# A change to a kernel

A Trainium2 kernel in Tile. Each change is traced through the code before it is run; then its result is given, and at the end why.

## The inputs

From the reference program:

~~~python
D_MODEL = 2048
BATCH = 1
SEQ = 256
DEPTH = 1
MLSTM_HEADS = 4
MLSTM_QK_DIM = 256
MLSTM_V_DIM = 512
MLSTM_QK_WIDTH = MLSTM_HEADS * MLSTM_QK_DIM
MLSTM_WIDTH = MLSTM_HEADS * MLSTM_V_DIM
CHUNK = 64
N_GATE_COLS = 4 * MLSTM_HEADS
LRU_WIDTH = D_MODEL
LRU_BLOCKS = 16
LRU_BLOCK_DIM = LRU_WIDTH // LRU_BLOCKS
LRU_C = 8.0
CONV_W = 4
CONV_LEFT = 2
N_DIR = 2
NORM_EPS = 1e-6
N_IN = 2 * MLSTM_QK_WIDTH + 3 * MLSTM_WIDTH + N_GATE_COLS + 2 * LRU_WIDTH + 2 * D_MODEL
kernel_name = "hybrid_mlstm_rglru_gated_parallel_encoder"
_drawn_inputs = setup_inputs
def setup_inputs(seed: int = 0) -> dict:
    key = jax.random.key(seed)
    ks = jax.random.split(key, 16)
    f32 = jnp.float32
    nrm = lambda k, shape, scale: jax.random.normal(k, shape, f32) * scale
    x = jax.random.normal(ks[0], (BATCH, SEQ, D_MODEL), f32)
    norm_g = 1.0 + nrm(ks[1], (DEPTH, D_MODEL), 0.02)
    w_in = nrm(ks[2], (DEPTH, D_MODEL, N_IN), D_MODEL ** -0.5)
    i_bias = nrm(ks[3], (DEPTH, 2 * MLSTM_HEADS), 0.1)
    f_bias = 3.0 + 3.0 * jax.random.uniform(ks[4], (DEPTH, 2 * MLSTM_HEADS), f32)
    b_if = jnp.concatenate([i_bias, f_bias], axis=-1)
    head_g = 1.0 + nrm(ks[5], (DEPTH, MLSTM_WIDTH), 0.02)
    conv_w = nrm(ks[6], (DEPTH, CONV_W, LRU_WIDTH), CONV_W ** -0.5)
    conv_b = nrm(ks[7], (DEPTH, LRU_WIDTH), 0.02)
    w_rg = nrm(ks[8], (DEPTH, N_DIR, 2, LRU_BLOCKS, LRU_BLOCK_DIM, LRU_BLOCK_DIM), LRU_BLOCK_DIM ** -0.5)
    b_rg = nrm(ks[9], (DEPTH, N_DIR, 2, LRU_WIDTH), 0.02)
    u = jax.random.uniform(ks[10], (DEPTH, N_DIR, LRU_WIDTH), f32, 0.9, 0.999)
    lru_lambda = jnp.log(u) - jnp.log1p(-u)
    w_branch_a = nrm(ks[11], (DEPTH, MLSTM_WIDTH, D_MODEL), MLSTM_WIDTH ** -0.5)
    w_branch_b = nrm(ks[12], (DEPTH, LRU_WIDTH, D_MODEL), LRU_WIDTH ** -0.5)
    w_out = nrm(ks[13], (DEPTH, D_MODEL, D_MODEL), D_MODEL ** -0.5)
    final_g = 1.0 + nrm(ks[14], (D_MODEL,), 0.02)
    return {"x": x, "norm_g": norm_g, "w_in": w_in, "b_if": b_if, "head_g": head_g,
            "conv_w": conv_w, "conv_b": conv_b, "w_rg": w_rg, "b_rg": b_rg,
            "lru_lambda": lru_lambda, "w_branch_a": w_branch_a, "w_branch_b": w_branch_b,
            "w_out": w_out, "final_g": final_g}
def setup_inputs(seed=0):
    import zlib
    import numpy as np
    out = dict(_drawn_inputs(seed))
    spreads = {}
    factors = {'norm_g': 4.261, 'head_g': 8.0, 'b_rg': 8.0, 'final_g': 2.783}
    for name, (base, spread) in spreads.items():
        noise = np.random.default_rng([zlib.crc32(name.encode()), seed]).standard_normal(out[name].shape)
        drawn = base * np.exp(spread * noise) if base else spread * noise
        out[name] = __import__('jax').numpy.asarray(drawn.astype(out[name].dtype))
    for name, factor in factors.items():
        out[name] = (out[name] * factor).astype(out[name].dtype)
    return out
~~~

## The kernel

This version passes the check below. Parts that the changes do not touch are left out, as marked.

~~~python
from contextlib import ExitStack
import numpy as np
import concourse.bass as bass
import concourse.tile as tile
from concourse import mybir
from concourse.masks import make_identity
from concourse._compat import with_exitstack
F32 = mybir.dt.float32
F32R = mybir.dt.float32r
AF = mybir.ActivationFunctionType
ALU = mybir.AluOpType
ACT = mybir.EngineType.Activation
P = 128
S = 256
D = 2048
KT = D // P
NB = 512
KC = 2
HP = 10000000
NH = 4
EPS = 1e-6
NEG = -1e30
S_WB, S_GB, S_GA, S_WA = [((0, 2, 4), (0, 2, 4))] * 4
S_OZ = (((4, 0), (2, 4)), ((4,), (1,)), ((4, 0), (2, 5)), ((4,), (0,)))
S_V = (((4,), (4,)), ((4,), (4,)))
S_WO = (0, 2, 4)
L_WB, L_GB, L_GA, L_WA = ((0, 2, 4), (0, 2, 4)), ((0, 2, 4), (0, 2, 4)), ((0, 2, 4), (0, 2, 4)), ((0, 2, 4), (1, 3, 5))
L_WO = (0, 2, 4)
H_FORMS = (4, 0)
PLAN = (dict(V=('c0', 'c1', 'c2', 'c3', '', 'g0', 'g1', '', '', '', 'g2 g3',),
             O=('', '', 'e0 e1', '', '', '', 'r1', 'r0 s0',),
             X=('s1 m0', 'm1 f0', '', '', 'h f1',)),
        dict(O=('c0', '', 'c1 c2 g0', '', '', '', '', 'c3 g1 g2', '', 'g3', '', 'e0',),
             X=('m0', 'e1 r0 m1', '', 'r1', 's1 f0', 's0 f1', '', 'h',)))
FIRST = ('', '', 'y0', '', '', 'y1',)
PK_NORM, PK_HEAD, PK_CB, PK_CW, PK_BRG, PK_LAM = 0, 1, 2, 3, 7, 11
BLK_Q, BLK_K, BLK_V, BLK_O, BLK_Z, BLK_XB, BLK_ZB, BLK_GA, BLK_GB = 0, 2, 4, 8, 12, 16, 20, 24, 28
def f(ap):
    return ap.bitcast(F32)
@with_exitstack
def hybrid_encoder(ctx: ExitStack, tc: tile.TileContext, x, xt, pk, bif, fg, wg, wi, wr, wa, wb, wo, out):
    nc = tc.nc
    pe, act, dve, pool, sp = nc.tensor, nc.scalar, nc.vector, nc.gpsimd, nc.sync
    cst = ctx.enter_context(tc.tile_pool(name="cst", bufs=1))
    slot = ctx.enter_context(tc.tile_pool(name="slot", bufs=1))
    wp = ctx.enter_context(tc.tile_pool(name="wp", bufs=1))
    hp = ctx.enter_context(tc.tile_pool(name="hp", bufs=1))
    pacc = ctx.enter_context(tc.tile_pool(name="pacc", bufs=2, space=bass.MemoryType.PSUM))
    paux = ctx.enter_context(tc.tile_pool(name="paux", bufs=1, space=bass.MemoryType.PSUM))
    uid = [0]
    def name(n):
        uid[0] += 1
        return f"{n}_{uid[0]}"
    def ct(shape, n, dt=F32):
        return cst.tile(shape, dt, tag=n, name=n)
    def sl(tag, dt=F32, cols=4096):
        return slot.tile([P, cols], dt, tag=tag, name=name("s" + tag))
    auxn = [0]
    def aux(i=None):
        if i is None:
            i = auxn[0] % 4
            auxn[0] += 1
        return paux.tile([P, NB], F32, tag=f"aux{i}", name=name("aux"))
    def acc_pair():
        t = pacc.tile([P, 2 * NB], F32, tag="acc", name=name("acc"))
        return [t[:, :NB], t[:, NB:]], t
    def urgent():
        uid[0] += 1
        return tc.high_priority(offset=HP - 30 * uid[0])
    class Cols:
        def __init__(self, tiles, width):
            self.tiles, self.width = tiles, width
        def __call__(self, a, b):
            i = a // self.width
            return self.tiles[i][:, a - i * self.width:b - i * self.width]
    queue, lanes = [], []
    last_dma, last_copy, last_sub = [None], [None], [None]
    def tick():
        if queue:
            c = queue.pop(0)
            if c is not None:
                c()
        for lane in lanes:
            for c in lane.pop(0) if lane else ():
                c()
    def drain_to(fn):
        while fn in queue:
            tick()
    def drain():
        while queue or any(lanes):
            tick()
        lanes.clear()
    first_dma = [None]
    def load_chunk(src, dst=None, tag="w", bufs=4, parts=1, between=()):
        with urgent():
            raw = wp.tile([P, KC * NB], F32, tag="raw", name=name("raw"), bufs=6)
            if dst is None:
                hi = wp.tile([P, KC * NB], F32R, tag=tag + "hi", name=name(tag + "hi"), bufs=bufs)
                lo = wp.tile([P, KC * NB], F32R, tag=tag + "lo", name=name(tag + "lo"), bufs=bufs)
            else:
                hi, lo = dst
            w = KC * NB // parts
            for i in range(parts):
                r = slice(i * w, (i + 1) * w)
                last_dma[0] = (act if between and i == 0 else sp).dma_start(raw[:, r], src[:, r]).ins
                if i == 0:
                    first_dma[0] = last_dma[0]
            for i in range(parts):
                r = slice(i * w, (i + 1) * w)
                if i < len(between):
                    between[i]()
                last_copy[0] = act.copy(hi[:, r], raw[:, r]).ins
                last_sub[0] = dve.tensor_sub(lo[:, r], raw[:, r], f(hi[:, r])).ins
        return hi, lo
    def block_nat(src, xhi, xlo):
        ps, _ = acc_pair()
        for kq in range(KT // KC):
            tick()
            hi, lo = load_chunk(src[kq])
            for kk in range(KC):
                k = kq * KC + kk
                wh, wl = hi[:, kk * NB:(kk + 1) * NB], lo[:, kk * NB:(kk + 1) * NB]
                for tb in range(2):
                    o = k * S + tb * P
                    a, b = xhi(o, o + P), xlo(o, o + P)
                    pe.matmul(ps[tb], a, wh, start=(k == 0), stop=False)
                    pe.matmul(ps[tb], a, wl, start=False, stop=False)
                    pe.matmul(ps[tb], b, wh, start=False, stop=(k == KT - 1))
        return ps
    def four(v):
        return v.rearrange("p (a b) -> p a b", b=S)
    def pair(src, xhi, xlo, forms, kqs, dst, b11, epilogue, sums=None, places=None, calm=False):
        aps = []
        accs = [acc_pair()[1] for _ in range(2)]
        banks = [[v[:, :NB], v[:, NB:]] for v in accs]
        began = set()
        places = places or kqs
        rest = [kq for kq in range(KT // KC) if kq not in kqs]
        seq = [kqs[places.index(i)] if i in places else rest.pop(0) for i in range(KT // KC)]
        kl = seq[-1]
        def mm(ps, a, b, wh, wl, stop):
            pe.matmul(ps, a, wh, start=id(ps) not in began, stop=False)
            began.add(id(ps))
            pe.matmul(ps, a, wl, start=False, stop=False)
            pe.matmul(ps, b, wh, start=False, stop=stop)
        def split(hi, lo, v):
            act.copy(hi, v)
            dve.tensor_sub(lo, v, f(hi))
        def wpair():
            return [wp.tile([P, KC * NB], F32R, tag=t, name=name(t), bufs=4) for t in ("whi", "wlo")]
        def products(kq, last):
            lf, rt_ = slice(0, NB), slice(NB, 2 * NB)
            with urgent():
                r1, r2 = [wp.tile([P, KC * NB], F32, tag="raw", name=name("raw"), bufs=6) for _ in range(2)]
                sp.dma_start(r1, src[0][kq])
                sp.dma_start(r2, src[1][kq])
                bh, bl = b11()
                split(bh, bl, r1[:, lf])
                if sums:
                    t1, t2 = sums()
                else:
                    t1, t2 = [four(hp.tile([P, 2 * NB], F32, tag=t, name=name("t"))) for t in ("vhi", "vlo")]
# ... lines 163 to 173 left out
            fm = forms[kq]
            def xb(kk, tb):
                o = (kq * KC + kk) * S + tb * P
                return xhi(o, o + P), xlo(o, o + P)
            def sf(i):
                return [v[:, i * P:(i + 1) * P] for v in fm]
            if not aps:
                aps.extend(aux(i) for i in range(4))
            p1, p5, p7, p6 = aps
            mm(p1, *xb(0, 0), bh, bl, last)
            mm(p5, *sf(0), h1[:, lf], l1[:, lf], last)
            mm(p7, *sf(2), h1[:, rt_], l1[:, rt_], last)
            mm(p6, *sf(1), h2[:, lf], l2[:, lf], last)
            mm(banks[0][1], *xb(1, 1), h2[:, rt_], l2[:, rt_], False)
            mm(banks[0][0], *xb(1, 0), h3[:, rt_], l3[:, rt_], False)
            mm(banks[1][0], *sf(3), h3[:, lf], l3[:, lf], False)
        def plain(kq, jj):
            hi, lo = load_chunk(src[jj][kq])
            for kk in range(KC):
                o = (kq * KC + kk) * S
                c = slice(kk * NB, (kk + 1) * NB)
                for tb in range(2):
                    mm(banks[jj][tb], xhi(o + tb * P, o + tb * P + P), xlo(o + tb * P, o + tb * P + P),
                       hi[:, c], lo[:, c], kq == kl and kk == KC - 1)
        last = max(places)
        for i, kq in enumerate(seq[:last + 1]):
            if kq in kqs:
                products(kq, i == last)
            else:
                for jj in range(2):
                    if lanes or not aps:
                        tick()
                    plain(kq, jj)
        p1, p5, p7, p6 = aps
        if not dst:
            dst.extend(hp.tile([P, 2 * NB], F32, tag=t, name=name(t)) for t in ("to", "zz"))
        (d11, d21), (d12, d22) = [(v[:, :NB], v[:, NB:]) for v in dst]
        with urgent():
            act.copy(d11, p1)
            dve.tensor_add(d12, p6, d11)
            dve.tensor_add(d21, p7, d12)
            dve.tensor_add(d12, p5, d12)
            dve.tensor_add(d22, p5, d21)
        for jj in range(2):
            for kq in seq[last + 1:]:
                tick()
                plain(kq, jj)
            with urgent():
                dve.tensor_add(dst[jj], dst[jj], accs[jj])
                if not calm:
                    epilogue(jj)
            if calm:
                epilogue(jj)
    def halves(t, i):
        return t[:, i * 1024:i * 1024 + NB], t[:, i * 1024 + NB:(i + 1) * 1024]
    def make_form(fm, full=None, parts=None, temp=None):
        u = xp.rearrange("p a b -> p (a b)") if temp is None else temp
        if full is None:
            full = u[:, NB:2 * NB]
            hi, lo = parts
            v = full if len(hi.shape) == 2 else full.rearrange("p (k s) -> p k s", s=S)
            dve.tensor_add(v, f(hi), f(lo))
        a11, a21, a12, a22 = [full[:, i * P:(i + 1) * P] for i in range(4)]
        s1, s2, s3, s4 = [u[:, i * P:(i + 1) * P] for i in range(4)]
        dve.tensor_add(s1, a21, a22)
        dve.tensor_sub(s2, s1, a11)
        dve.tensor_sub(s3, a11, a21)
        dve.tensor_sub(s4, a12, s2)
        act.copy(fm[0], u[:, :NB])
        dve.tensor_sub(fm[1], u[:, :NB], f(fm[0]))
    def block_first(src, xhi, xlo, pre=()):
        ps, _ = acc_pair()
        for kq in range(KT // KC):
            tick()
            hi, lo = pre[kq] if kq < len(pre) else load_chunk(src[kq])
            for kk in range(KC):
                k = kq * KC + kk
                a, b = xhi(k * S, (k + 1) * S), xlo(k * S, (k + 1) * S)
                for m in range(4):
                    o = kk * NB + m * P
                    wh, wl = hi[:, o:o + P], lo[:, o:o + P]
                    dst = ps[m // 2][:, (m % 2) * S:(m % 2 + 1) * S]
                    first = k == 0 and m % 2 == 0
                    last = k == KT - 1
                    pe.matmul(dst, wh, a, start=first, stop=False, skip_group_check=True)
                    pe.matmul(dst, wh, b, start=False, stop=False, skip_group_check=True)
                    pe.matmul(dst, wl, a, start=False, stop=last, skip_group_check=True)
        return ps
    def half_tr(src, half, after=None, turn=False):
        ps, both = acc_pair()
        for kq in range(4):
            tick()
            hi, lo = load_chunk(src[half * 4 + kq])
            tiles = [(kq * 4 + kk, m, kk * S + m * P) for kk in range(4) for m in range(2)]
            for high in (False, True) if turn and kq % 2 else (True, False):
                for k, m, o in tiles:
                    if high:
                        pe.matmul(ps[m], hi[:, o:o + P], hl_t[:, 2 * k * S:2 * (k + 1) * S],
                                  start=(k == 0), stop=(turn and k == KT - 1), skip_group_check=True)
                    else:
                        pe.matmul(ps[m][:, :S], lo[:, o:o + P], hhi(k * S, (k + 1) * S),
                                  start=False, stop=(not turn and k == KT - 1), skip_group_check=True)
            if after:
                after(kq)
        return both.rearrange("p (m q s) -> p m q s", m=2, q=2)
    def fold(dst, both):
        t = hp.tile([P, NB], F32, tag="fold", name=name("fold"), bufs=1)
        t3 = t.rearrange("p (m s) -> p m s", m=2)
        with urgent():
            act.copy(t3, both[:, :, 1, :])
            d3 = dst if len(dst.shape) == 3 else dst.rearrange("p (m s) -> p m s", m=2)
            dve.tensor_add(d3, both[:, :, 0, :], t3)
        return dst
    def evac_split(dst_hi, dst_lo, ps):
        with urgent():
            act.copy(dst_hi, ps)
            dve.tensor_sub(dst_lo, ps, f(dst_hi))
    pks = ct([P, 13, KT], "pks")
    wu = ct([P, 1], "wu")
    with urgent():
        warm = sl("PT")[:, :P]
        dve.memset(warm, 0.0)
        wps = aux()
        for _ in range(11):
            pe.matmul(wps[:, :P], warm, warm, start=True, stop=True)
    xs = sl("A")
    hl_t = sl("HL", F32R, 8192)
    def hhi(a, b):
        return hl_t[:, a + a // S * S:a + a // S * S + b - a]
    def hlo(a, b):
        return hl_t[:, a + a // S * S + S:a + a // S * S + S + b - a]
    xn = sl("B")
    ssq = ct([P, 2, 2], "ssq")
    ng_ = ct([P, KT], "ngain")
    def x_norm(k):
        with urgent():
            g = ng_[:, k:k + 1]
            v = xs[:, k * S:(k + 1) * S]
            act.mul(hhi(k * S, (k + 1) * S), v, g)
            dve.scalar_tensor_tensor(out=hlo(k * S, (k + 1) * S), in0=v, scalar=g,
                                     in1=f(hhi(k * S, (k + 1) * S)), op0=ALU.mult, op1=ALU.subtract)
    def x_piece(i):
        r = slice(i * 2 * S, (i + 1) * 2 * S)
        with urgent():
            sp.dma_start(xs[:, r], xt[:, r])
            x_norm(2 * i)
            x_norm(2 * i + 1)
    with urgent():
        act.dma_start(ng_, pk[:, PK_NORM, :])
        dve.memset(wu, 0.0)
        for k in range(2):
            sp.dma_start(xs[:, k * S:(k + 1) * S], xt[:, k * S:(k + 1) * S])
    def x_first():
        with urgent(), tc.issue_after(first_dma[0]):
            act.copy(wu, wu)
        x_norm(0)
    def x_second():
        with urgent():
            act.copy(xs[:1, 4 * S:4 * S + 1], wu[:1, :])
        x_norm(1)
    pre = [load_chunk(wi[BLK_Q][0], parts=2, between=[x_first, x_second])]
    for i in range(1, 3):
        x_piece(i)
        pre.append(load_chunk(wi[BLK_Q][i], parts=3 - i))
    sp.dma_start(pks, pk)
    queue += [None, None] + [lambda i=i: x_piece(i) for i in range(3, 8)]
    est = sl("E")
    eoff = [0]
    def et(shape):
        n = int(np.prod(shape[1:]))
        o = eoff[0]
        eoff[0] += n
        v = est[:shape[0], o:o + n]
        if len(shape) == 3:
            v = v.rearrange("p (a b) -> p a b", b=shape[2])
        return v
    ident = ct([P, P], "ident")
    make_identity(nc, ident)
    wgs = et([P, KT * 16])
    sp.dma_start(wgs, wg)
    bifs = ct([32, 1], "bifs")
    pool.memset(bifs, 0.0)
    sp.dma_start(bifs[:16, :], bif)
    mhalf = ct([P, 1], "mhalf")
    pool.memset(mhalf, -0.5)
# ... lines 359 to 374 left out
    rt = hp.tile([P, 2 * NB], F32R, tag="vhi", name="rt")
    st_ = hp.tile([P, 2 * NB], F32R, tag="vlo", name="st_")
    wgp = rt[:, :KT * 32].rearrange("p (k c) -> p k c", c=32)
    selr = st_.rearrange("p (a b) -> p a b", b=P)
    arh, arl = rt[:, 512:768], rt[:, 768:1024]
# ... lines 380 to 386 left out
    NS = 48
# ... lines 388 to 392 left out
    RECT = {(0, 0): (0, P), (0, 1): (0, S), (1, 0): (0, S), (1, 1): (P, S)}
    gst = {}
    def wtv(dh, tb):
        if not wt_:
            wt_.append(sl("A"))
        return wt_[0][:, (dh * 2 + tb) * S:(dh * 2 + tb + 1) * S]
    diag = et([P, S])
    def r_load(i):
        tb, hf = i // 2, i % 2
        v = xn[:, i * 1024:(i + 1) * 1024]
        with tc.issue_after(last_dma[0]):
            sp.dma_start(v, x[tb * P:(tb + 1) * P, hf * 1024:(hf + 1) * 1024])
        act.activation(v, v, AF.Square, accum_out=ssq[:, tb, hf:hf + 1])
    def r_sum():
        for tb in range(2):
            dve.tensor_scalar(rstd[:, tb:tb + 1], ssq[:, tb, 0:1], ssq[:, tb, 1:2], 1.0 / D,
                              op0=ALU.add, op1=ALU.mult)
        dve.tensor_scalar_add(rstd, rstd, EPS)
        for tb in range(2):
            pool.tensor_tensor(rstd[:, tb:tb + 1], rstd[:, tb:tb + 1], mhalf, op=ALU.pow)
            dve.tensor_scalar_mul(diag[:, tb * P:(tb + 1) * P], ident, rstd[:, tb:tb + 1])
        dve.tensor_scalar_mul(rq, rstd, 1.0 / 16.0)
    def r_row():
        ps = aux()
        pe.matmul(ps[:, :S], ones, diag, start=True, stop=True)
        dve.tensor_copy(rbc, ps[:, :S])
    hn = []
    def x_scale(i):
        if i == 0:
            hn.append(sl("B"))
        for k in range(4 * i, 4 * i + 4):
            r = slice(k * S, (k + 1) * S)
            dve.scalar_tensor_tensor(out=hn[0][:, r], in0=xs[:, r], scalar=ng_[:, k:k + 1], in1=rbc,
                                     op0=ALU.mult, op1=ALU.mult)
    def h_renew(i):
        h4 = hl_t[:, i * 8 * S:(i + 1) * 8 * S].rearrange("p (k q s) -> p k q s", q=2, s=S)
        v = hn[0][:, i * 4 * S:(i + 1) * 4 * S].rearrange("p (k s) -> p k s", s=S)
        with urgent():
            act.copy(h4[:, :, 0, :], v)
            dve.tensor_sub(h4[:, :, 1, :], v, f(h4[:, :, 0, :]))
    def g_proj():
# ... lines 434 to 436 left out
        gps = aux()
        for k in range(KT):
            pe.matmul(gps[:32, :], wgp[:, k, :], hl_t[:, 2 * k * S:2 * (k + 1) * S],
                      start=(k == 0), stop=(k == KT - 1))
        act.copy(gT[:32], gps[:32, S:])
        dve.tensor_add(gT[:32], gT[:32], gps[:32, :S])
# ... lines 443 to 447 left out
        for tb in range(2):
# ... lines 449 to 468 left out
    def g_cum():
        cps = aux()
        cv = cps[:, :16].rearrange("p (t c) -> p t c", t=2)
        for i, (m, o, v) in enumerate(((uu, cv[:, :, 0:4], spl[:, 8:16]), (ll, cv[:, :, 4:8], spl[:, 0:8]),
                                       (ones, cps[:, 4:12], spl[:, 4:12]))):
            pe.matmul(o, m, v, start=(i == 0), stop=(i == 2), skip_group_check=True)
        cum = ct([P, 2, 8], "cum")
        dve.tensor_copy(cum, cv)
# ... lines 477 to 479 left out
                       cum.rearrange("p t (d c) -> p t d c", d=2))
        dve.tensor_scalar_mul(c8, spl[:, 16:], -8.0)
        dve.tensor_scalar_mul(c4, spl[:, 16:], 4.0)
    def g_rows():
        aps = aux()
        for tb in range(2):
            pe.transpose(aps[:, tb * P:(tb + 1) * P], an[:, tb, :], ident)
        dve.tensor_copy(ar, aps[:, :S])
        dve.tensor_tensor_scan(mr[0:32, :], ar[0:32, :], ar[0:32, :], 0.0, op0=ALU.max, op1=ALU.max)
        dve.tensor_tensor_scan(mr[32:64, ::-1], ar[32:64, ::-1], ar[32:64, ::-1], 0.0, op0=ALU.max, op1=ALU.max)
        act.copy(arh, ar)
        dve.tensor_sub(arl, ar, f(arh))
    def g_max():
        mps = aux()
        for tb in range(2):
            pe.transpose(mps[:, tb * P:(tb + 1) * P], mr[:, tb * P:(tb + 1) * P], ident)
        mpv = mps[:, :2 * P].rearrange("p (t d r) -> p t d r", t=2, d=4)[:, :, 0:2, 0:4]
        dve.tensor_scalar_mul(negM.rearrange("p t (d c) -> p t d c", d=2), mpv, -1.0)
        dve.tensor_add(em, negM, gst["cum"])
        act.activation(em, em, AF.Exp)
    def g_wts(h):
        for dh in (h, 4 + h):
            d = dh // 4
            ps = aux()
            pe.matmul(ps[:, :S], selr[:, dh, :], arh, start=True, stop=False)
            pe.matmul(ps[:, :S], selr[:, dh, :], arl, start=False, stop=True)
            for tb in range(2):
                a, b = RECT[(d, tb)]
                if d == 0:
                    mask = mf[:, P:] if tb == 0 else mf
                else:
                    mask = mb if tb == 0 else mb[:, :P]
                w = wtv(dh, tb)[:, a:b]
                dve.scalar_tensor_tensor(out=w, in0=ps[:, a:b], scalar=negM[:, tb, dh:dh + 1], in1=mask,
                                         op0=ALU.add, op1=ALU.add)
                act.activation(w, w, AF.Exp)
    queue += [lambda: r_load(0), None, lambda: r_load(1), None, lambda: r_load(2), None, lambda: r_load(3), r_sum,
              None, r_row, g_proj, lambda: x_scale(0), g_nat, lambda: x_scale(1), lambda: x_scale(2),
              lambda: x_scale(3), g_cum, g_rows, None, g_max]
    queue += [lambda h=h: g_wts(h) for h in range(NH)]
    ptt = sl("PT", F32R)
    pthi, ptlo = ptt[:, :NH * 2 * S], ptt[:, NH * 2 * S:]
    qkh, qkl = {}, {}
    def qk_block(blk, key, i, pre=()):
        ps = block_first(wi[blk], hhi, hlo, pre) if pre else None
        for m in range(2):
            r = slice(m * NB, (m + 1) * NB)
            if ps:
                v = ps[m]
            else:
                v = hp.tile([P, 2 * NB], F32, tag="to" if m == 0 else "zz", name=name("kt"))[:, :NB]
                fold(v, half_tr(wi[blk], m, turn=True))
            if m == 0:
                qkh[key] = sl(f"C{i}", F32R, 1024)
                qkl[key] = sl(f"D{i}", F32R, 1024)
            if key[0] == "k":
                if i == 1:
                    drain_to(r_row)
                with urgent():
                    v3 = v.rearrange("p (m s) -> p m s", m=2)
                    dve.tensor_mul(v3, v3, rbc2)
            evac_split(qkh[key][:, r], qkl[key][:, r], v)
    def s_mul(h):
        i, o = h // 2, (h % 2) * NB
        ps = aux()
        for tb in range(2):
            n = 0
            for kk in range(2):
                qo = o + kk * S + tb * P
                ko = o + kk * S
                qh_, ql_ = qkh["q", i][:, qo:qo + P], qkl["q", i][:, qo:qo + P]
                kh_, kl_ = qkh["k", i][:, ko:ko + S], qkl["k", i][:, ko:ko + S]
                for a, b in ((qh_, kh_), (qh_, kl_), (ql_, kh_)):
                    pe.matmul(ps[:, tb * S:(tb + 1) * S], a, b, start=(n == 0), stop=(n == 5))
                    n += 1
        den = hp.tile([P, 2, 2], F32, tag="den", name=name("den"), bufs=2)
        for d in range(2):
            dh = d * 4 + h
            for tb in range(2):
                a, b = RECT[(d, tb)]
                w = wtv(dh, tb)[:, a:b]
                dve.scalar_tensor_tensor(out=w, in0=ps[:, tb * S + a:tb * S + b], scalar=rq[:, tb:tb + 1], in1=w,
                                         op0=ALU.mult, op1=ALU.mult, accum_out=den[:, tb, d:d + 1])
        rd = hp.tile([P, 2, 2], F32, tag="rd", name=name("rd"), bufs=2)
        ev = em.rearrange("p t (d c) -> p t d c", d=2)[:, :, :, h]
        dve.scalar_tensor_tensor(out=rd, in0=den, scalar=-1.0, in1=den, op0=ALU.mult, op1=ALU.max)
        dve.tensor_tensor(rd, rd, ev, op=ALU.max)
        dve.reciprocal(rd, rd)
        for tb in range(2):
            full, part = (1, 0) if tb == 0 else (0, 1)
            wf = wtv(full * 4 + h, tb)
            a, b = RECT[(part, tb)]
            wpart = wtv(part * 4 + h, tb)[:, a:b]
            dve.tensor_scalar_mul(wf, wf, rd[:, tb, full:full + 1])
            dve.scalar_tensor_tensor(out=wf[:, a:b], in0=wpart, scalar=rd[:, tb, part:part + 1], in1=wf[:, a:b],
                                     op0=ALU.mult, op1=ALU.add)
    def s_tr(h):
        pt = aux()
        for tb in range(2):
            full = 1 if tb == 0 else 0
            wf = wtv(full * 4 + h, tb)
            for sb in range(2):
                pe.transpose(pt[:, sb * S + tb * P:sb * S + (tb + 1) * P], wf[:, sb * P:(sb + 1) * P], ident)
        o = h * NB
        evac_split(pthi[:, o:o + NB], ptlo[:, o:o + NB], pt)
    for i in range(2):
        qk_block(BLK_Q + i, ("q", i), 2 * i, pre if i == 0 else ())
        qk_block(BLK_K + i, ("k", i), 2 * i + 1)
        queue += [None, None, lambda i=i: s_mul(2 * i), lambda i=i: s_mul(2 * i + 1), None, None]
        queue += [lambda i=i: s_tr(2 * i), lambda i=i: s_tr(2 * i + 1)]
    xp = ct([P, 4, S + 3], "xp")
# ... lines 591 to 593 left out
    def rg_block(j):
        def taps(i):
            both = half_tr(wi[BLK_XB + j], i, h_renew if j == 0 and i == 1 else None)
            if j == 0 and i == 1:
                drain()
                rg["hs"] = sl("E")
            v = xp[:, 2 * i:2 * i + 2, 2:S + 2]
            fold(v, both)
            if j == 0:
                with urgent():
                    dve.tensor_mul(v, v, rbc2)
# ... lines 605 to 609 left out
        def conv(n):
            c = 4 * j + n
            r = slice(n * S, (n + 1) * S)
            v = xc[:, r]
            act.activation(v, xp[:, n, 0:S], AF.Identity, scale=pks[:, PK_CW, c:c + 1], bias=pks[:, PK_CB, c:c + 1])
            for t in range(1, 4):
                dve.scalar_tensor_tensor(out=v, in0=xp[:, n, t:t + S], scalar=pks[:, PK_CW + t, c:c + 1], in1=v,
                                         op0=ALU.mult, op1=ALU.add)
            act.copy(xh[:, r], v)
            dve.tensor_sub(xl[:, r], v, f(xh[:, r]))
# ... lines 620 to 622 left out
        def unit(d, n):
# ... lines 624 to 627 left out
            for g in range(2):
                o = (n * 2 + g) * P
                dst = gp[:, g * S:(g + 1) * S]
                pe.matmul(dst, whi[:, o:o + P], xh[:, r], start=True, stop=False)
                pe.matmul(dst, whi[:, o:o + P], xl[:, r], start=False, stop=False)
                pe.matmul(dst, wlo[:, o:o + P], xh[:, r], start=False, stop=True)
            for i, v in ((0, av[d]), (1, iv[d])):
                act.activation(v[:, r], gp[:, i * S:(i + 1) * S], AF.Sigmoid,
                               bias=pks[:, PK_BRG + d * 2 + i, c:c + 1])
            dc = d * KT + c
            st["a"] = act.activation(tv[d][:, r], av[d][:, r], AF.Tanh, scale=c4[:, dc:dc + 1]).ins
        def gates(d, half):
            if half == 0:
                st["w"] = load_chunk(wr[j, d])
                av[d], iv[d] = [sl(f"C{2 * d + i}", F32, 1024) for i in range(2)]
                if d:
                    tv[d] = sl("D3", F32, 1024)
            unit(d, 2 * half)
            unit(d, 2 * half + 1)
            if half:
                dve.tensor_mul(iv[d], iv[d], xc)
        def decay(d):
            with tc.issue_after(st["a"]), tc.issue_after(last_copy[0]):
                for n in range(4):
                    r = slice(n * S, (n + 1) * S)
                    dc = d * KT + 4 * j + n
                    i = act.activation(av[d][:, r], av[d][:, r], AF.Exp, scale=c8[:, dc:dc + 1])
            st["a"] = i.ins
        def root(d):
            with tc.issue_after(st["a"]), tc.issue_after(last_copy[0]):
                st["a"] = act.activation(tv[d], tv[d], AF.Sqrt).ins
        def scan(d):
            with tc.issue_after(last_sub[0]):
                dve.scalar_tensor_tensor(out=tv[d], in0=av[d], scalar=1.0, in1=tv[d], op0=ALU.add, op1=ALU.mult)
                dve.tensor_mul(tv[d], tv[d], iv[d])
                for n in range(4):
                    r = slice(n * S, (n + 1) * S)
                    if d == 0:
                        dve.tensor_tensor_scan(hv[:, r], av[d][:, r], tv[d][:, r], 0.0, op0=ALU.mult, op1=ALU.add)
                    else:
                        dve.tensor_tensor_scan(iv[d][:, r][:, ::-1], av[d][:, r][:, ::-1], tv[d][:, r][:, ::-1], 0.0,
                                               op0=ALU.mult, op1=ALU.add)
        def both_ways():
            with tc.issue_after(last_sub[0]):
                dve.tensor_add(hv, hv, iv[1])
# ... lines 673 to 678 left out
        lane = [[] for _ in range(64)]
        first = 0
        for phase, n in (("Y", 4 if j else 0), ("V", 0 if j % 2 else 16 - 2 * len(S_V[j // 2][0])), ("O", 16 - 2 * len(S_OZ[j][0])),
                         ("X", 8), ("W", 0)):
            for i, names in enumerate(PLAN[j % 2].get(phase, ())):
                lane[first + i] += [lambda n=n, w=work: w[n]() for n in names.split()]
            if phase == "V" and j == 0:
                for i, names in enumerate(FIRST):
                    lane[i] += [lambda n=n, w=work: w[n]() for n in names.split()]
            first += n
        lanes.append(lane)
        if j:
# ... lines 691 to 693 left out
    def h_parts(kq):
        h4 = hl_t[:, kq * 4 * S:(kq + 1) * 4 * S].rearrange("p (k q s) -> p k q s", q=2, s=S)
        return [h4[:, :, q, :] for q in range(2)]
    def forms_h(kq):
        make_form(hf[kq], parts=h_parts(kq), temp=rg["hs"][:, 3072:])
    def b11_head(h):
        if h < 3:
            return yas["l"][:, 2048:2560], yas["l"][:, 2560:3072]
        return pthi[:, :NB], ptlo[:, :NB]
    def sums_head(h):
        if h % 2 == 0:
            return lambda: (xp[:, :, 2:S + 2], four(hp.tile([P, 2 * NB], F32, tag="zz", name=name("t"))))
    def values(h):
        if h == 0:
            yas["h"], yas["l"] = sl("A", F32R), sl("B", F32R)
            hf.update({kq: halves(sl(f"F{kq}", F32R, 1024), 0) for kq in H_FORMS})
            for i, kq in enumerate(H_FORMS):
                rg["work"][f"y{i}"] = lambda kq=kq: forms_h(kq)
        dst = []
        def epi(jj):
            if jj:
                v = yas["h"][:, 3072:], yas["l"][:, 3072:]
            else:
                v = [hp.tile([P, 2 * NB], F32R, tag=t, name=name(t)) for t in ("vhi", "vlo")]
            vals[h + jj] = v
            act.copy(v[0], dst[jj])
            dve.tensor_sub(v[1], dst[jj], f(v[0]))
        kqs, places = S_V[h // 2]
        pair((wi[BLK_V + h], wi[BLK_V + h + 1]), hhi, hlo, hf, kqs, dst, lambda: b11_head(h), epi,
             None, places)
    vals = {}
    def head(h):
        vhi, vlo = vals[h]
        yah, yal = yas["h"], yas["l"]
        def epi_oz(jj):
            to, zz = dst
            if jj == 0:
                act.activation(to, to, AF.Sigmoid)
            else:
                act.activation(zz, zz, AF.Silu)
                dve.tensor_mul(zz, zz, to)
        dst = []
        kqs, places = S_OZ[h]
        pair((wi[BLK_O + h], wi[BLK_Z + h]), hhi, hlo, hf, kqs, dst, lambda: b11_head(h), epi_oz,
             sums_head(h), places)
        to, zz = dst
        sq = hp.tile([P, 2], F32, tag="sq", name=name("sq"), bufs=2)
        def mix(tb):
            num = aux()
            n = 0
            for sb in range(2):
# ... lines 745 to 747 left out
                for a, b in ((ph, vh), (ph, vl), (pl, vh)):
                    pe.matmul(num, a, b, start=(n == 0), stop=(n == 5))
                    n += 1
            v = to[:, tb * NB:(tb + 1) * NB]
            s_ = sq[:, tb:tb + 1]
            act.activation(v, num, AF.Square, accum_out=s_)
            pool.tensor_scalar(s_, s_, 1.0 / NB, EPS, op0=ALU.mult, op1=ALU.add)
            pool.tensor_tensor(s_, s_, mhalf, op=ALU.pow)
            dve.scalar_tensor_tensor(out=v, in0=num, scalar=s_, in1=zz[:, tb * NB:(tb + 1) * NB],
                                     op0=ALU.mult, op1=ALU.mult)
        def fin(half):
            pt = aux()
            for j in range(2):
                m = half * 2 + j
                for tb in range(2):
                    pe.transpose(pt[:, j * S + tb * P:j * S + (tb + 1) * P],
                                 to[:, tb * NB + m * P:tb * NB + (m + 1) * P], ident)
            for j in range(2):
                c = h * 4 + half * 2 + j
                g = pks[:, PK_HEAD, c:c + 1]
                src = pt[:, j * S:(j + 1) * S]
                act.mul(yah[:, c * S:(c + 1) * S], src, g)
                dve.scalar_tensor_tensor(out=yal[:, c * S:(c + 1) * S], in0=src, scalar=g,
                                         in1=f(yah[:, c * S:(c + 1) * S]), op0=ALU.mult, op1=ALU.subtract)
        rg["work"].update({f"m{i}": lambda i=i: mix(i) for i in range(2)})
# ... lines 773 to 783 left out
    def form(x, kq, i, **kw):
        fslot[x, kq] = halves(fm_t[0], i)
        make_form(fslot[x, kq], **kw)
    def h_form(kq, i):
        form("h", kq, i, parts=h_parts(kq))
    def ya_form(kq, i):
        form("a", kq, i, parts=[t(kq * NB, (kq + 1) * NB) for t in (yah, yal)])
    def forms(x):
        return {kq: v for (n, kq), v in fslot.items() if n == x}
    for kq, v in hf.items():
# ... lines 794 to 796 left out
    early = [lambda kq=kq, i=i: h_form(kq, i) for kq, i in zip(k_h, (3, 0, 1))]
    early += [lambda kq=kq, i=i: ya_form(kq, i) for kq, i in zip(k_ya[:1], (3, 0, 1)[len(early):])]
    for j in range(4):
        for i in range(2):
            both = half_tr(wi[BLK_ZB + j], i)
            if i == 0:
                zt = hp.tile([P, 2 * NB], F32, tag="zz" if j else "vhi", name=name("zt"))
                sg = hp.tile([P, 2 * NB], F32, tag="to" if j else "vlo", name=name("sg"))
            fold(zt[:, i * NB:(i + 1) * NB], both)
        act.activation(sg, zt, AF.Silu)
        dve.tensor_mul(sg, sg, hs[:, j * 1024:(j + 1) * 1024])
# ... lines 808 to 815 left out
        for kq in (2 * j, 2 * j + 1):
# ... lines 817 to 822 left out
    def b11():
        nb11[0] += 1
        v = hp.tile([P, 2 * NB], F32R, tag=("to", "zz")[nb11[0] % 2], name=name("b11"))
        return v[:, :NB], v[:, NB:]
    sgb = sl("E")
    sgv = [sgb[:, j * 1024:(j + 1) * 1024] for j in range(4)]
    for p in range(2):
        pair((wb[2 * p], wb[2 * p + 1]), ybh, ybl, forms("b"), S_WB[p], sgv[2 * p:2 * p + 2], b11, lambda jj: None, None, L_WB[p])
    for fn in early[1:]:
        fn()
    for p in range(2):
        gb = [sl(f"D{2 * p + i}", F32, 1024) for i in range(2)]
        def epi_gb(jj, p=p, gb=gb):
            act.activation(gb[jj], gb[jj], AF.Sigmoid)
            dve.tensor_mul(sgv[2 * p + jj], sgv[2 * p + jj], gb[jj])
        pair((wi[BLK_GB + 2 * p], wi[BLK_GB + 2 * p + 1]), hhi, hlo, forms("h"), S_GB[p], gb, b11, epi_gb, None, L_GB[p])
    ga = []
    for p in range(2):
        ga += [sl(f"C{2 * p + i}", F32, 1024) for i in range(2)]
        def epi_ga(jj, p=p):
            act.activation(ga[2 * p + jj], ga[2 * p + jj], AF.Sigmoid)
        pair((wi[BLK_GA + 2 * p], wi[BLK_GA + 2 * p + 1]), hhi, hlo, forms("h"), S_GA[p], ga[2 * p:], b11, epi_ga, None, L_GA[p])
    for i, kq in enumerate(k_ya[1:]):
        ya_form(kq, 1 + i)
    m_t = sl("HL", F32R, 8192)
    mh, ml = Cols([m_t[:, :4096]], 4096), Cols([m_t[:, 4096:]], 4096)
    for p in range(2):
        wd = [sl(f"D{2 * p + i}", F32, 1024) for i in range(2)]
        def fin_m(j, half):
            pt = aux()
            for i in range(2):
                m = half * 2 + i
                for tb in range(2):
                    pe.transpose(pt[:, i * S + tb * P:i * S + (tb + 1) * P],
                                 ga[j][:, tb * NB + m * P:tb * NB + (m + 1) * P], ident)
            o = j * 1024 + half * NB
            evac_split(mh(o, o + NB), ml(o, o + NB), pt)
        def epi_wa(jj, p=p, wd=wd):
            j = 2 * p + jj
            dve.tensor_mul(ga[j], ga[j], wd[jj])
            dve.tensor_add(ga[j], ga[j], sgv[j])
            if jj:
                queue.extend([None] * (1 - p))
                queue.extend([lambda i=i, h=h: fin_m(i, h) for i in (2 * p, 2 * p + 1) for h in range(2)])
        pair((wa[2 * p], wa[2 * p + 1]), yah, yal, forms("a"), S_WA[p], wd, b11, epi_wa, None, L_WA[p], calm=True)
    y = sl("A")
    fgt = sl("PT")
    fgs, sqs = fgt[:, :D], fgt[:, D:]
    sp.dma_start(y.rearrange("p (t d) -> p t d", t=2), x.rearrange("(t p) d -> p t d", p=P))
    sp.dma_start(fgs, fg.broadcast_to([P, D]))
    yss = ct([P, 2, 6], "yss")
    dve.memset(yss, 0.0)
    dve.memset(yss[:, :, 5:6], EPS)
    ys = ct([P, 4], "ys")
    def out_piece(tb, a, b, col, ps, last=False):
        v = y[:, tb * D + a:tb * D + b]
        q = sqs[:, tb * NB:tb * NB + b - a]
        dve.tensor_add(v, v, ps)
        if last:
            s_, t_ = ys[:, tb:tb + 1], ys[:, 2 + tb:3 + tb]
            dve.reduce_sum(t_, yss[:, tb, :], axis=mybir.AxisListType.X)
            dve.scalar_tensor_tensor(out=q, in0=v, scalar=1.0 / D, in1=v, op0=ALU.mult, op1=ALU.mult,
                                     accum_out=yss[:, tb, 4:5])
            act.activation(s_, yss[:, tb, 4:5], AF.Sqrt, bias=t_)
            dve.reciprocal(s_, s_)
        else:
            act.activation(q, v, AF.Square, scale=D ** -0.5, accum_out=yss[:, tb, col:col + 1])
            dve.tensor_mul(v, v, fgs[:, a:b])
    ps = block_nat(wo[2], mh, ml)
    for tb in range(2):
        out_piece(tb, 2 * NB, 3 * NB, 2, ps[tb])
    et_ = sl("E", F32R)
    mf_ = {kq: halves(et_, i) for i, kq in enumerate(S_WO)}
    for kq in S_WO:
        make_form(mf_[kq], parts=[t(kq * NB, (kq + 1) * NB) for t in (mh, ml)])
    dst = [sl(f"D{jj}", F32, 1024) for jj in range(2)]
    def epi_wo(jj):
        for tb in range(2):
            out_piece(tb, jj * NB, (jj + 1) * NB, jj, dst[jj][:, tb * NB:(tb + 1) * NB])
    pair((wo[0], wo[1]), mh, ml, mf_, S_WO, dst, b11, epi_wo, None, L_WO)
    lw = sl("B", F32R)
    ch = []
    for kq in range(8):
        if kq < 4:
            ch.append(load_chunk(wo[3][kq], dst=[sl(f"C{kq}", F32R, 1024), lw[:, kq * 1024:(kq + 1) * 1024]]))
        else:
            ch.append(load_chunk(wo[3][kq]))
    for tb, a, b, col in ((0, 0, NB, 3), (1, 0, S, 3), (1, S, NB, 4)):
        ps = aux()[:, :b - a]
        for k in range(KT):
            hi, lo = ch[k // KC]
            c = (k % KC) * NB
            wh, wl = hi[:, c + a:c + b], lo[:, c + a:c + b]
            o = k * S + tb * P
            xa, xb = mh(o, o + P), ml(o, o + P)
            pe.matmul(ps, xa, wh, start=(k == 0), stop=False)
            pe.matmul(ps, xa, wl, start=False, stop=False)
            pe.matmul(ps, xb, wh, start=False, stop=(k == KT - 1))
        out_piece(tb, 3 * NB + a, 3 * NB + b, col, ps, b == NB)
        if b < NB:
            continue
        s_ = ys[:, tb:tb + 1]
        v = y[:, tb * D + 3 * NB + a:(tb + 1) * D]
        dve.tensor_mul(v, v, fgs[:, 3 * NB + a:])
        for q in range(4):
            v = y[:, tb * D + q * NB:tb * D + (q + 1) * NB]
            if q == 1:
                act.mul(v, v, s_)
            else:
                dve.tensor_scalar_mul(v, v, s_)
            (sp, act)[q % 2].dma_start(out[tb * P:(tb + 1) * P, q * NB:(q + 1) * NB], v)
def _chunks(w):
    n = w.shape[1] // NB
    return np.ascontiguousarray(
        w.reshape(KT // KC, KC, P, n, NB).transpose(3, 0, 2, 1, 4).reshape(n, KT // KC, P, KC * NB))
def _pairs(c, j, kqs, n=1):
    for kq in kqs:
        u, v = c[j, kq].copy(), c[j + n, kq].copy()
        c[j, kq] = np.concatenate([u[:, :NB], v[:, :NB]], axis=1)
        c[j + n, kq] = np.concatenate([v[:, NB:], u[:, NB:]], axis=1)
def _halves(w):
    n = w.shape[1] // NB
    return np.ascontiguousarray(
        w.reshape(4, 4, P, n, 2, S).transpose(3, 4, 0, 2, 1, 5).reshape(n, 8, P, 4 * S))
def kernel(**inputs):
    import concourse.bacc as _bacc
    from concourse.bass_utils import run_bass_kernel_spmd as _run
    a = {n: np.asarray(v) for n, v in inputs.items()}
    w_in = a["w_in"][0]
    wi = _chunks(np.concatenate([w_in[:, :8192], w_in[:, 8208:]], axis=1))
    for lo, hi, a0 in ((BLK_Q + 1, BLK_V, 512), (BLK_XB, BLK_GA, 8208)):
        wi[lo:hi] = _halves(w_in[:, a0:a0 + (hi - lo) * NB])
    wa, wb, wo = (_chunks(a[n][0]) for n in ("w_branch_a", "w_branch_b", "w_out"))
    for p in range(2):
        for c, j, kqs in ((wb, 0, S_WB), (wi, BLK_GB, S_GB), (wi, BLK_GA, S_GA), (wa, 0, S_WA)):
            _pairs(c, j + 2 * p, kqs[p])
        _pairs(wi, BLK_V + 2 * p, S_V[p][0])
    _pairs(wo, 0, S_WO)
    for h in range(NH):
        _pairs(wi, BLK_O + h, S_OZ[h][0], BLK_Z - BLK_O)
    cols = [v.reshape(-1, KT, P) for v in (a["norm_g"][0][None], a["head_g"][0][None], a["conv_b"][0][None],
                                           a["conv_w"][0], a["b_rg"][0].reshape(4, D), a["lru_lambda"][0])]
    arrays = {
        "x": np.ascontiguousarray(a["x"][0]),
        "xt": np.ascontiguousarray(a["x"][0].T.reshape(KT, P, S).transpose(1, 0, 2).reshape(P, KT * S)),
        "pk": np.ascontiguousarray(np.concatenate(cols, axis=0).transpose(2, 0, 1)),
        "bif": np.ascontiguousarray(a["b_if"][0].reshape(16, 1)),
        "fg": np.ascontiguousarray(a["final_g"].reshape(1, D)),
        "wg": np.ascontiguousarray(
            w_in[:, 8192:8208].reshape(KT, P, 16).transpose(1, 0, 2).reshape(P, KT * 16)),
        "wi": wi,
        "wr": np.ascontiguousarray(
            a["w_rg"][0].reshape(2, 2, 4, 4, P, P).transpose(2, 0, 4, 3, 1, 5).reshape(4, 2, P, 1024)),
        "wa": wa,
        "wb": wb,
        "wo": wo,
    }
    nc = _bacc.Bacc("TRN2", target_bir_lowering=False, num_devices=1, dynamic_dma_scratch_size=1024)
    args = [nc.dram_tensor(n, v.shape, mybir.dt.from_np(v.dtype), kind="ExternalInput").ap()
            for n, v in arrays.items()]
    args.append(nc.dram_tensor("out", (S, D), F32, kind="ExternalOutput").ap())
    with tile.TileContext(nc, schedule_with_timeline_sim=True) as tc:
        hybrid_encoder(tc, *args)
    r = _run(nc, [arrays], core_ids=[0])
    return r.results[0]["out"].reshape(1, S, D)
~~~

## The check

Each version is built for the chip and then run in the instruction-level simulator with its race detector on. The run must end, and the outputs must be finite and agree with the reference within bounds. A version can fail by a data race, a semaphore race, a deadlock, NaN or inf, wrong values, a read of memory that it has not written, or a refusal by the build. The simulator fills memory that was never written with NaN and refuses most reads of bytes that still belong to an earlier tile. Tile gives a tile its slot at its first write; tiles of one tag take their slots in the order in which the code first writes them, while other ready work may be reordered; a deadlock over slots is found when the kernel is built.

## Change 1, to the kernel above

~~~diff
--- before.py
+++ after.py
@@ -241,24 +241,21 @@
         dve.tensor_sub(s4, a12, s2)
         act.copy(fm[0], u[:, :NB])
         dve.tensor_sub(fm[1], u[:, :NB], f(fm[0]))
-    def block_first(src, xhi, xlo, pre=()):
-        ps, _ = acc_pair()
+    def block_first(src, pre=()):
+        ps = acc_pair()[0] + acc_pair()[0]
         for kq in range(KT // KC):
             tick()
             hi, lo = pre[kq] if kq < len(pre) else load_chunk(src[kq])
-            for kk in range(KC):
-                k = kq * KC + kk
-                a, b = xhi(k * S, (k + 1) * S), xlo(k * S, (k + 1) * S)
-                for m in range(4):
-                    o = kk * NB + m * P
-                    wh, wl = hi[:, o:o + P], lo[:, o:o + P]
-                    dst = ps[m // 2][:, (m % 2) * S:(m % 2 + 1) * S]
-                    first = k == 0 and m % 2 == 0
-                    last = k == KT - 1
-                    pe.matmul(dst, wh, a, start=first, stop=False, skip_group_check=True)
-                    pe.matmul(dst, wh, b, start=False, stop=False, skip_group_check=True)
-                    pe.matmul(dst, wl, a, start=False, stop=last, skip_group_check=True)
-        return ps
+            tiles = [(kq * KC + kk, m, kk * NB + m * P) for kk in range(KC) for m in range(4)]
+            for high in (False, True) if kq % 2 else (True, False):
+                for k, m, o in tiles:
+                    if high:
+                        pe.matmul(ps[m], hi[:, o:o + P], hl_t[:, 2 * k * S:2 * (k + 1) * S],
+                                  start=(k == 0), stop=(k == KT - 1), skip_group_check=True)
+                    else:
+                        pe.matmul(ps[m][:, :S], lo[:, o:o + P], hhi(k * S, (k + 1) * S),
+                                  start=False, stop=False, skip_group_check=True)
+        return [v.rearrange("p (m q s) -> p m q s", m=1, q=2) for v in ps]
     def half_tr(src, half, after=None, turn=False):
         ps, both = acc_pair()
         for kq in range(4):
@@ -278,10 +275,11 @@
         return both.rearrange("p (m q s) -> p m q s", m=2, q=2)
     def fold(dst, both):
         t = hp.tile([P, NB], F32, tag="fold", name=name("fold"), bufs=1)
-        t3 = t.rearrange("p (m s) -> p m s", m=2)
+        n = both.shape[1]
+        t3 = t[:, :n * S].rearrange("p (m s) -> p m s", m=n)
         with urgent():
             act.copy(t3, both[:, :, 1, :])
-            d3 = dst if len(dst.shape) == 3 else dst.rearrange("p (m s) -> p m s", m=2)
+            d3 = dst if len(dst.shape) == 3 else dst.rearrange("p (m s) -> p m s", m=n)
             dve.tensor_add(d3, both[:, :, 0, :], t3)
         return dst
     def evac_split(dst_hi, dst_lo, ps):
@@ -521,13 +519,14 @@
     pthi, ptlo = ptt[:, :NH * 2 * S], ptt[:, NH * 2 * S:]
     qkh, qkl = {}, {}
     def qk_block(blk, key, i, pre=()):
-        ps = block_first(wi[blk], hhi, hlo, pre) if pre else None
+        ps = block_first(wi[blk], pre) if pre else None
         for m in range(2):
             r = slice(m * NB, (m + 1) * NB)
+            v = hp.tile([P, 2 * NB], F32, tag="to" if m == 0 else "zz", name=name("kt"))[:, :NB]
             if ps:
-                v = ps[m]
+                for i in range(2):
+                    fold(v[:, i * S:(i + 1) * S], ps[2 * m + i])
             else:
-                v = hp.tile([P, 2 * NB], F32, tag="to" if m == 0 else "zz", name=name("kt"))[:, :NB]
                 fold(v, half_tr(wi[blk], m, turn=True))
             if m == 0:
                 qkh[key] = sl(f"C{i}", F32R, 1024)
~~~

### Trace

1. The hunks, in order.
 - `block_first`: drops the `xhi, xlo` parameters. It takes two `acc` tiles (four PSUM banks) instead of one, makes 512-column matmuls over `hl_t` for the high weights and 256-column ones for the low weights, and returns four views of shape [128, 1, 2, 256].
 - `fold`: the block count `n` comes from `both.shape[1]`; the `fold` tile of tag "fold" (bufs=1) is sliced to `n * S`.
 - `qk_block`: calls the new `block_first`, always allocates `v` from tag "to" or "zz", and adds an inner loop `for i in range(2)` around two folds. It touches the name `i`, which also selects slot tags `C{i}` and `D{i}`.

2. PSUM capacity. `pacc` has bufs=2, each tile 1024 fp32, which is two 2 KiB banks. `acc_pair()[0] + acc_pair()[0]` concatenates two lists into four bank views: m=0,1 in the first tile and m=2,3 in the second. `paux` holds four more banks, so eight in all, unchanged. Does the next `acc_pair`, in `half_tr` for the K block, find a slot? The four folds are the last readers of the two tiles, and none of them needs a later `acc` tile. Closed.

3. Accumulation flags. At kq=0 the order is (True, False): for k=0, m=0..3 the high matmul has `start=(k == 0)` and writes all 512 columns of its own bank; k=1 accumulates. The low matmuls then add to columns 0..255, whose bits are set. At kq=3 (odd) the low ones run first onto set bits. At kq=7, also odd, the high ones run last, and k=15 carries `stop=(k == KT - 1)` as the final write of each bank. Each bank holds one group, so one `first_mm` clears no other group's bits; the Trainium skill gives the bank by 32-partition quadrant as the zero region. Closed.

4. Operands. `hl_t[:, 2 * k * S:2 * (k + 1) * S]` for k=5 is 2560..3071. `hhi(1280, 1536)` starts at 1280 + 5*256 = 2560, and `hlo` starts 256 later, so the slice holds hi then lo of h. Columns 0..255 receive Wh·hi plus Wl·hi, columns 256..511 receive Wh·lo. The same three products remain. Who writes them first? k=0,1 come from `x_first` and `x_second`, k=2..5 from `x_piece(1)` and `x_piece(2)` before the call. The queue starts with two `None`, so `x_piece(3)` (k=6,7) runs in the tick of kq=2, ahead of its use at kq=3; `x_piece(7)` (k=14,15) runs at kq=6, ahead of kq=7. Written before read.

5. `fold` shapes. For a `block_first` view, `both.shape[1]` is 1, `t3` is [128, 1, 256], and `both[:, :, 1, :]` is [128, 1, 256]. The destination `v[:, i * S:(i + 1) * S]` is 2-D, 256 wide, rearranged with m=1. For `half_tr` results n=2, which gives the former shapes. Each instruction has one PSUM input plus SBUF. Closed.

6. `v` contents. `v` is [128, 512]; the two folds fill 0..255 from `ps[2*m]` and 256..511 from `ps[2*m+1]`, which are output blocks 2m and 2m+1. The old layout had m // 2 select the bank and m % 2 the half, hence the same order. `evac_split` then reads all 512 columns, all written. Closed for data.

7. The name `i`. The signature is `def qk_block(blk, key, i, pre=()):` and the new line is `for i in range(2):`. Does the loop overwrite the parameter before it is used? Python has no block scope, so yes, whenever `ps` is truthy. That is the call `qk_block(BLK_Q + 0, ("q", 0), 0, pre)`, since `pre` has three chunks. At m=0 the loop leaves i=1. Then `if m == 0: qkh[key] = sl(f"C{i}", F32R, 1024)` allocates tag C1, and `qkl[key]` tag D1, instead of C0 and D0. `r` was computed from m, so the columns are right. At m=1 nothing is allocated.

8. The next call is `qk_block(BLK_K + 0, ("k", 0), 1)`. `pre` is empty, so `ps` is None, the loop is skipped and i stays 1. It allocates C1 and D1 again, for k. The pool is `slot` with bufs=1, so tag C1 has one slot, now asked for by two tiles: q0 first, then k0.

9. Can q0 be released before k0 is first written? A release depends on all accessors of the tile. q0's readers are in `s_mul(0)` and `s_mul(1)`, queued only after both blocks: `qh_, ql_ = qkh["q", i]...` and `kh_, kl_ = qkh["k", i]...` feed `for a, b in ((qh_, kh_), (qh_, kl_), (ql_, kh_))`. Every such matmul reads a q0 tile together with a k0 tile, so it needs k0 written by `evac_split`. That write, `act.copy(dst_hi, ps)`, needs slot C1, which q0 holds until those matmuls end. D1 has the same cycle through `(qh_, kl_)` and `(ql_, kh_)`.

10. Can reordering break the cycle? No: the matmul needs the k0 data, the k0 write needs the slot, and the slot needs the matmul. Priority changes none of the three edges. No second slot exists, and C0 stays unused until `gates`. The other pair is sound: q1 and k1 go through `half_tr` with i=2 and i=3, so they use distinct tags C2 and C3.

11. Remaining places. "to" and "zz" are each requested in turn by q0 and k0; their readers are local (`evac_split`, or `tensor_mul` and then `evac_split`), so q0's use of those two tags forms no cycle. The left-out lines do not bear on this, since `qk_block` and `s_mul` are printed in full.

12. Weighing. The matmul arithmetic and the folds hold. The overwritten `i` puts q0 and k0 into single-slot tags C1 and D1 while both must be live at once in `s_mul`. The wait is circular on every schedule, and a deadlock over slots is found when the kernel is built, before any value is computed. The forecast is a deadlock.

Verdict before the run: it deadlocks (chance of passing: 2 in 100).

### Result

The version deadlocked.

~~~text
DeadlockException: Deadlock detected!
Tile sC1_103_489 (needed by I-505, InstTensorCopy from kernel.py::287) is waiting for a slot of tag 'C1' of pool 'slot' (bufs=1); all of that tag's slots are held by sC1_74_379.
Tile kt_133_661 (needed by I-778, InstTensorTensor from kernel.py::283) is waiting for a slot of tag 'to' of pool 'hp' (bufs=1); all of that tag's slots are held by kt_83_392.
Tile fold_182_908 (needed by I-909, InstTensorCopy from kernel.py::281) is waiting for a slot of tag 'fold' of pool 'hp' (bufs=1); all of that tag's slots are held by fold_153_776.
Tile acc_186_914 (needed by I-935, InstMatmult from kernel.py::268) is waiting for a slot of tag 'acc' of pool 'pacc' (bufs=2); all of that tag's slots are held by acc_134_662, acc_159_784.
Tile whi_220_1068 (needed by I-1071, InstTensorCopy from kernel.py::112) is waiting for a slot of tag 'whi' of pool 'wp' (bufs=4); all of that tag's slots are held by whi_191_930, whi_197_966, whi_201_988, whi_205_1010.
Tile raw_255_1249 (needed by I-1252, InstDMACopy from kernel.py::105) is waiting for a slot of tag 'raw' of pool 'wp' (bufs=6); all of that tag's slots are held by raw_219_1067, raw_226_1115, raw_230_1137, raw_234_1159, raw_245_1198, raw_251_1227.
If the tiles on a line above must be live at the same time, raise bufs= for their tag or give some of them another tag.
  line 983, in kernel: with tile.TileContext(nc, schedule_with_timeline_sim=True) as tc:
~~~

## Trying a fix

Steps 7 to 9 found this fault. sC1_103_489 is the hi tile of k0, asked for by `act.copy(dst_hi, ps)`, and sC1_74_379 is q0's tile, put in tag C1 by the overwritten `i`. The later lines of the message queue behind it. The inner loop needs its own name.

~~~diff
--- before.py
+++ after.py
@@ -525,6 +525,6 @@
             v = hp.tile([P, 2 * NB], F32, tag="to" if m == 0 else "zz", name=name("kt"))[:, :NB]
             if ps:
-                for i in range(2):
-                    fold(v[:, i * S:(i + 1) * S], ps[2 * m + i])
+                for b in range(2):
+                    fold(v[:, b * S:(b + 1) * S], ps[2 * m + b])
             else:
                 fold(v, half_tr(wi[blk], m, turn=True))
~~~

With the loop over `b`, the parameter stays 0 for q0, so its tiles take C0 and D0 while k0 takes C1 and D1, and both can be live in `s_mul`. The name `b` is used nowhere else in `qk_block`. The two-tile `acc` request, the single `fold` slot and the accumulation flags are then built and run in full for the first time; counted from the code, four banks and sequential folds hold. A small risk remains in the bounds. Chance of passing: 92 in 100.

The patched version passed the check.

The run confirms that distinct tags for q0 and k0 close the wait, and that the new matmul order, the four `acc` banks and the folds stay within the check's bounds; the patched version was not run on a chip. The patch cures the fault for the check by renaming one loop variable, adds no order and gives up no part of the change. No other printed loop in `qk_block` reassigns `i`.

## Why change 1 failed

Python gives a `for` loop no scope of its own, so its variable replaces a parameter of the same name for the rest of the call. The slot rule is shown by the message: with bufs=1, a second tile of a tag in one pool waits until the first is released, so two tiles of one pool that one matmul reads need two tags or a larger bufs. Before the change no loop inside `qk_block` reassigned `i`, so q0 took C0 and D0.

On a chip. The build stops while the instructions are being ordered, so no program exists and nothing reaches a chip.

The trace in hindsight. The forecast was right, with the right cause; steps 7 to 9 decided it. One slip: step 9 says "q0's readers are in `s_mul(0)` and `s_mul(1)`", but the tile of q0 in C1 is also read by `dve.tensor_sub(dst_lo, ps, f(dst_hi))` in `evac_split`; that read ends early and leaves the cycle as it is. Step 7's "At m=1 nothing is allocated" holds for the C and D tags only: `v` takes a "zz" tile there and each `fold` takes a "fold" tile. Step 5's "Each instruction has one PSUM input plus SBUF" fits the `dve.tensor_add`; the `act.copy` has the PSUM input alone. The recounts in steps 3, 4 and 6 hold (k=5 spans 2560 to 3071). The first build stopped before any value was computed; the patched version then passed with the new matmul order and folds in place.

To carry over. When an edit adds a loop inside a function whose parameter selects slot tags, check that the loop variable does not overwrite that parameter before its last use in the call, and recompute which tag each later tile takes in a pool with bufs=1.
